# A change to a kernel

A Trainium2 kernel in raw Bass. Each change is traced through the code before it is run; then its result is given, and at the end why.

## The inputs

From the reference program:

~~~python
D_MODEL = 1024
BATCH = 1
SEQ = 512
DEPTH = 1
DEC_BATCH = 8
DEC_SEQ = 4
PAST_LEN = 2048
PAGE_SIZE = 128
H_A = 8
NOPE_DIM = 64
ROPE_DIM = 32
V_DIM = 64
Q_LORA = 768
KV_LORA = 256
MLA_THETA = 10000.0
H_B = 8
HD_B = 64
ROT_B = HD_B // 4
ROPE_THETA = 500000.0
DILATIONS = ((128, 1), (512, 4), (2048, 16))
WIN_MAX = 2048
BAND_BLOCK = 128
Q_BLOCK = 128
D_FF = -(-8 * D_MODEL // (3 * 256)) * 256
PLE_DIM = 256
EPS = 1e-6
NEG_INF = -1e30
B_WIDTH = H_B * HD_B
_A_END = Q_LORA + KV_LORA + ROPE_DIM
SPLIT_POINTS = (Q_LORA, Q_LORA + KV_LORA, _A_END, _A_END + B_WIDTH, _A_END + 2 * B_WIDTH)
IN_WIDTH = _A_END + 3 * B_WIDTH
MIX_WIDTH = H_A * V_DIM + H_B * HD_B
kernel_name = 'hybrid_mla_dilated_swa_decoder_step'
_drawn_inputs = setup_inputs
def setup_inputs(seed: int = 0) -> dict:
    key = jax.random.key(seed)
    keys = list(jax.random.split(key, 40))
    f32 = jnp.float32
    def nrm(shape, scale=1.0):
        return jax.random.normal(keys.pop(), shape, f32) * scale
    def gain(n):
        return 1.0 + 0.05 * jax.random.normal(keys.pop(), (DEPTH, n), f32)
    def dense(i, o):
        return nrm((DEPTH, i, o), i ** -0.5)
    n_pages = PAST_LEN // PAGE_SIZE
    n_used = DEC_BATCH * n_pages
    n_pool = n_used + max(1, n_used // 4)
    win_buf = min(WIN_MAX, PAST_LEN)
    page_table = jax.random.permutation(keys.pop(), n_pool)[:n_used].reshape(DEC_BATCH, n_pages).astype(jnp.int32)
    return {
        'x_prompt': nrm((BATCH, SEQ, D_MODEL)),
        'x_sample': nrm((DEC_BATCH, DEC_SEQ, D_MODEL)),
        'cache_latent': nrm((DEPTH, n_pool, PAGE_SIZE, KV_LORA)),
        'cache_krope': nrm((DEPTH, n_pool, PAGE_SIZE, ROPE_DIM)),
        'cache_swa_k': nrm((DEPTH, DEC_BATCH, win_buf, H_B, HD_B)),
        'cache_swa_v': nrm((DEPTH, DEC_BATCH, win_buf, H_B, HD_B)),
        'page_table': page_table,
        'p_prompt': nrm((DEPTH, BATCH, SEQ, PLE_DIM)),
        'p_sample': nrm((DEPTH, DEC_BATCH, DEC_SEQ, PLE_DIM)),
        'g_attn': gain(D_MODEL),
        'w_in': dense(D_MODEL, IN_WIDTH),
        'g_qa': gain(Q_LORA),
        'w_qb': dense(Q_LORA, H_A * (NOPE_DIM + ROPE_DIM)),
        'g_kva': gain(KV_LORA),
        'w_kvb': dense(KV_LORA, H_A * (NOPE_DIM + V_DIM)),
        'g_qn': gain(NOPE_DIM),
        'g_qr': gain(ROPE_DIM),
        'g_kn': gain(NOPE_DIM),
        'g_kr': gain(ROPE_DIM),
        'g_qs': gain(HD_B),
        'g_ks': gain(HD_B),
        'g_oa': gain(H_A * V_DIM),
        'g_ob': gain(B_WIDTH),
        'w_o': dense(MIX_WIDTH, D_MODEL),
        'g_ffn': gain(D_MODEL),
        'w_gate': dense(D_MODEL, D_FF),
        'w_up': dense(D_MODEL, D_FF),
        'w_down': dense(D_FF, D_MODEL),
        'g_ple': gain(D_MODEL),
        'w_ple_gate': dense(D_MODEL, D_MODEL),
        'b_ple_gate': nrm((DEPTH, D_MODEL), 0.02),
        'w_ple_proj': dense(PLE_DIM, D_MODEL),
    }
def setup_inputs(seed=0):
    import zlib
    import numpy as np
    out = dict(_drawn_inputs(seed))
    spreads = {}
    factors = {'g_qr': 5.034, 'g_kn': 2.971, 'g_ple': 8.0, 'b_ple_gate': 52.78}
    for name, (base, spread) in spreads.items():
        noise = np.random.default_rng([zlib.crc32(name.encode()), seed]).standard_normal(out[name].shape)
        drawn = base * np.exp(spread * noise) if base else spread * noise
        out[name] = __import__('jax').numpy.asarray(drawn.astype(out[name].dtype))
    for name, factor in factors.items():
        out[name] = (out[name] * factor).astype(out[name].dtype)
    return out
~~~

## The kernel

This version passes the check below. Parts that the changes do not touch are left out, as marked.

~~~python
from contextlib import ExitStack
import concourse.bass as bass
from concourse import mybir
F32 = mybir.dt.float32
F32R = mybir.dt.float32r
I32 = mybir.dt.int32
ACT = mybir.ActivationFunctionType
ALU = mybir.AluOpType
AX = mybir.AxisListType
MAX_ALL = bass.bass_isa.ReduceOp.max
P = 128
D = 1024
KD = D // P
NP_ = 512
NB, NQ = 8, 4
NS = NB * NQ
T = NP_ + NS
HT = T // 2
H = 8
NOPE, ROPE, HQ = 64, 32, 96
QL, KVL = 768, 256
KQ, KC = QL // P, KVL // P
DFF = 2816
KF = DFF // P
HD = 64
HP = H // 2
# ... lines 27 to 29 left out
EPS = 1e-6
NEG = -1e30
SC_A = HQ ** -0.5
SC_B = HD ** -0.5
NIN = 21
NU = 17
U_LAT, U_KR, U_QS, U_KS, U_VS, U_SP = 6, 8, 9, 13, 17, 23
# ... lines 37 to 50 left out
C_ONE, C_RS, C_RQ, C_ID, C_Z = (i * P for i in range(5))
C_MA = 5 * P
# ... lines 53 to 58 left out
C_MN = C_SQ + T
C_MX = C_MN + NB * 32
C_W, W_ROW = C_MN, 32
C_MW = C_MN + H * P
# ... lines 63 to 71 stand in the diff
W_DN = W_GU + 2 * HALVES[0]
W_GU2 = W_DN + KD
W_DN2 = W_GU2 + 2 * HALVES[1]
W_PL = W_DN2 + KD
def build(nc, x, cst, gains, win, wqb, wk, wv, wkt, wo, wgu, wdn, wdn2, wpl, plt, pgt, pgl, ck, cv, pt,
          y, o_lat, o_kr, o_ks, o_vs, o_ck, o_cv):
    with ExitStack() as ctx:
# ... lines 79 to 86 left out
        def sb(name, shape, dt=F32):
            n = 1
            for x in shape[1:]:
                n *= x
            return at(name, shape, room(n), dt)
        def sem(name):
            return ctx.enter_context(nc.semaphore(name))
        hT = sb("hT", [P, KD, T])
# ... lines 95 to 102 left out
        QN, QR = aT[:, 0:HP, :], uT[:, U_SP:U_SP + 2, :]
# ... lines 104 to 115 left out
        KN = kv2[:, 0:2048].rearrange("p (t n) -> p t n", n=512)
        vB = kv2[:, 2048:4096].rearrange("p (t n) -> p t n", n=512)
# ... lines 118 to 120 left out
        vNew = sb("vNew", [P, 512])
# ... lines 122 to 126 left out
        C = sb("C", [P, NC_])
        G = sb("G", [P, NG])
# ... lines 129 to 131 left out
        R = sb("R", [P, 2, T])
        tmp = sb("tmp", [P, 2, T])
# ... lines 134 to 142 left out
        ET = big[:, RING * PGW:RING * PGW + S_ALL].rearrange("p (t c) -> p t c", c=32)
        tf = tmp[:, :, :].rearrange("p a n -> p (a n)")
        qaAll = tf[:, 0:512].rearrange("p (b c) -> p b c", b=NB)
# ... lines 146 to 152 stand in the diff
        sNew = sb("sNew", [NS, 2, NB * 32])
        mNew = sb("mNew", [P, 2, NB])
        mr, m2, nm, den, rec = (sb(n, [P, 2]) for n in ("rowmax", "rowmax2", "negmax", "den", "recip"))
        mX = sb("mX", [P, 2, 4])
        warm = sb("warm", [P, 1])
        st = sb("st", [P, 3, 4, 2])
        ptab = sb("ptab", [1, NB * NPG], I32)
        ps = [ctx.enter_context(nc.psum_tensor(f"ps{i}", [P, 2, 512], F32)) for i in range(4)]
        s_x = [sem(f"x_in{k}") for k in range(KD // 2)]
        s_c, s_c2, s_g, s_wk, s_wkt, s_plt, s_pt = (sem(n) for n in (
            "const_in", "tables_in", "gains_in", "wkv_in", "wkt_in", "plt_in", "ptab_in"))
        w_in_ = [sem(f"w_in{i}") for i in range(2)]
        w_hi, w_lo = sem("w_hi"), sem("w_lo")
        n_tmp, n_hi, n_lo = sem("norm_tmp"), sem("norm_hi"), sem("norm_lo")
        h_tmp, h_hi, h_lo, pl_hi, pl_lo = (sem(n) for n in ("hid_tmp", "hid_hi", "hid_lo", "plt_hi", "plt_lo"))
        cq_hi, cq_lo = sem("cq_hi"), sem("cq_lo")
        wk_hi, wk_lo, p_hi, p_lo = (sem(n) for n in ("wk_hi", "wk_lo", "page_hi", "page_lo"))
        w_used = sem("unit_done")
        n_acc, n_clr = sem("squares_added"), sem("squares_cleared")
        n_rc, n_bc = sem("norm_reciprocal"), sem("norm_spread")
        n_sq, n_squ, n_rt, n_out, n_rot, n_nc, n_rope = (sem(n) for n in (
            "norm_sq", "norm_summed", "norm_root", "norm_out", "rot_mm", "rope_cos", "rope_out"))
        vs_mm, vs_ev, in_ev, qb_ev, k_mm, k_ev, v_mm, v_ev = (sem(n) for n in (
            "vs_mm", "vs_ev", "in_ev", "qb_ev", "k_mm", "k_ev", "v_mm", "v_ev"))
        tn_mm, tn_ev, kn_sq, kn_ss = (sem(n) for n in ("latnew_mm", "latnew_ev", "knew_sq", "knew_ssq"))
        n_rr, kn_q, kn_s = sem("rot_read"), sem("keys_sq"), sem("keys_summed")
        p_nr = sem("new_scores_read")
        a_s, a_sm, a_e, a_p, a_t, a_tc, a_pv, a_o, a_nm = (sem(n) for n in (
            "att_scores", "att_max", "att_exp", "att_recip_spread", "att_turned", "att_turned_sb", "att_pv", "att_out",
            "att_negmax"))
        dve = sem("dve_chain")
        p_read = sem("prep_read")
        p_qg, p_ab, p_all = (sem(n) for n in ("prep_qg", "prep_absorb_mm", "prep_all"))
        q_ab, p_new, p_nw, z_new, k_raw, k_sq, k_ss, k_rt = (sem(n) for n in (
            "queries_laid", "new_scores_mm", "new_scores", "new_rows_cleared", "kraw_mm", "kraw_sq", "kraw_ssq", "key_root"))
        m_sc, w_sc, m_sub, w_max, m_x, m_mx, m_nm, m_e, m_et = (sem(n) for n in (
            "mla_scores", "win_scores", "mla_scores_read", "win_scores_read", "rowmax_masked", "max_mm", "max_read",
            "exp", "exp_turned"))
        w_pv, m_pv, m_dn, m_rc, m_on, m_tt, w_o, m_o = (sem(n) for n in (
            "win_pv", "mla_pv", "den_mm", "den_recip", "out_scaled", "out_turned", "win_out", "mla_out"))
# ... lines 193 to 198 stand in the diff
        out_c, out_s, out_y = sem("copies_out"), sem("states_out"), sem("y_out")
        def cm(off, rows=slice(0, P), n=P):
            return C[rows, off:off + n]
        FULL, MID = slice(0, P), slice(NOPE, HQ)
        groups = []
        def group(tiles, gain, n=None, z=None, w=T, rope=None, split=None, acc=False, nr=2, wcol=None, late=False):
            groups.append(dict(src=tiles, dst=tiles, rows=FULL, n=n, gain=gain, z=z, w=w, rope=rope, split=split, acc=acc,
                               nr=nr, wcol=wcol, late=late))
            return len(groups) - 1
# ... lines 208 to 214 stand in the diff
        g_ks = [group([uT[:, U_KS + i, :]], G_KS, z=Z_64, rope=rope_b, wcol=C_W + (HP + i) * P) for i in range(HP)]
        g_cq = group([None] * KQ, None, z=Z_CQ, nr=0)
        g_qr = [group([QR[:, i, :]], G_QR, z=Z_32, rope=rope_a, nr=4, wcol=C_X + i * P) for i in range(2)]
        g_qn = [group([QN[:, i, :]], G_QN, z=Z_64, wcol=C_W + (HP + i) * P) for i in range(HP)]
        g_oa = group([aT[:, k, :] for k in range(HP)], G_OA, H * HD, split=(oHi, oLo))
        g_ob = group([aT[:, HP + k, :] for k in range(HP)], G_OB, H * HD, split=(oHi[:, HP:KD, :], oLo[:, HP:KD, :]))
        g_f = group([hT[:, k, :] for k in range(KD)], G_FFN, D, split=a_split, acc=True, late=True)
        g_p = group([hT[:, k, :] for k in range(KD)], G_PLE, D, split=a_split, acc=True, late=True)
        g_kn = [group([KN[:, i, :]], G_KN, z=Z_64, w=NP_, wcol=C_W + i * P) for i in range(HP)]
# ... lines 224 to 242 stand in the diff
            return ps[3 - g_qn.index(g) % 2] if g in g_qn else ps[2] if g == g_qr[1] else ps[3]
        def rot_pair(g):
            return ps[g_qr.index(g)] if g in g_qr else ps[3]
        def row_of(g):
            p, t = pack_of[g]
            return sum(groups[x]["nr"] for x in packs[p][:t])
        def sum_rows(p):
            if groups[packs[p][0]]["z"] is None:
                return FULL
            base = NOPE if p == P_KH else W_ROW
            return slice(base, base + sum(groups[g]["nr"] for g in packs[p]))
# ... lines 254 to 261 stand in the diff
        def norm_squares(g):
            for j in range(len(groups[g]["src"])):
                norm_square(g, j)
        def acc_square(g, j, m=0):
            if isinstance(m, int) and m + j < 2:
                nc.scalar.wait_ge(n_squ, sums_before[g])
            else:
                nc.scalar.wait_ge(n_acc, m + (accs_before[g] + j - 1))
            src = hT[:, bass.ds(m + j, 1), :].rearrange("p t n -> p (t n)")
            nc.scalar.activation(sq[:, j % 2, :], src, ACT.Square).then_inc(n_sq, 1)
        def acc_clear(g):
            nc.vector.memset(R[:, 1 - pack_of[g][0] % 2, :], 0.0).then_inc(n_clr, 1)
        def dve_accumulate(g, j, m=0):
            acc = R[:, 1 - pack_of[g][0] % 2, :]
            nc.vector.wait_ge(n_clr, [x for x in range(len(groups)) if groups[x]["acc"]].index(g) + 1)
            nc.vector.wait_ge(n_acc, m + (accs_before[g] + j))
            nc.vector.wait_ge(n_sq, m + (tiles_before[g] + j + 1))
# ... lines 279 to 284 stand in the diff
            nc.vector.wait_ge(n_hi, splits_before[g] + j + 1)
            nc.vector.scalar_tensor_tensor(out=aLo[:, j, :], in0=hT[:, j, :], scalar=G[:, gc:gc + 1], in1=aHi[:, j, :].bitcast(F32),
                                           op0=ALU.mult, op1=ALU.subtract).then_inc(n_lo, 1)
        def norm_root(p):
            g, w, rows = packs[p][-1], groups[packs[p][-1]]["w"], sum_rows(p)
            if p == P_KH:
                nc.scalar.wait_ge(kn_s, HP)
            else:
                nc.scalar.wait_ge(n_squ, sums_before[g + 1])
# ... lines 294 to 300 stand in the diff
        def act_hi(g):
# ... lines 302 to 308 stand in the diff
        def act_norm_split(p, between=None):
            if not groups[packs[p][0]]["acc"]:
                norm_squares(packs[p][0])
            norm_root(p)
            if between:
                between()
            act_hi(packs[p][0])
# ... lines 316 to 319 left out
            nc.vector.tensor_tensor(q["split"][1][:, j, :], tmp[:, k % 2, :], q["split"][0][:, j, :].bitcast(F32),
                                    ALU.subtract).then_inc(n_lo, 1)
        def act_weight(u, width, i=0):
            nc.scalar.wait_ge(w_in_[u % 2], i * 8 + 16 * (u // 2 + 1))
            if u >= 2:
                nc.scalar.wait_ge(w_used, i + (u - 1))
            nc.scalar.activation(wHi[:, u % 2, 0:width], ring[:, u % 2, 0:width], ACT.Copy).then_inc(w_hi, 1)
        def dve_weight(u, width, i=0):
            nc.vector.wait_ge(w_hi, i + (u + 1))
            nc.vector.tensor_tensor(wLo[:, u % 2, 0:width], ring[:, u % 2, 0:width], wHi[:, u % 2, 0:width].bitcast(F32),
                                    ALU.subtract).then_inc(w_lo, 1)
        def sum_ones(g):
            q, p = groups[g], pack_of[g][0]
            out = sum_rows(p)
            if q["z"] is None:
                return C[:, C_ONE:C_ONE + P]
            start = q["z"] + (15 - row_of(g) if q["nr"] else 0)
            return C[:, start:start + out.stop - out.start]
# ... lines 338 to 344 stand in the diff
                last = nc.tensor.matmul(ps[2][out, a, 0:hw], sum_ones(g), sq[:, k % 2, a * hw:(a + 1) * hw],
                                        start=(j == 0 and t == 0), stop=(j == len(q["src"]) - 1 and g == packs[p][-1]),
                                        skip_group_check=True)
            last.then_inc(n_squ, 1)
        def pe_norm(g):
            q, p = groups[g], pack_of[g][0]
            if q["acc"]:
                hw, out = q["w"] // 2, sum_rows(p)
                nc.tensor.wait_ge(n_rt, sums_free[p])
                nc.tensor.wait_ge(n_acc, accs_before[g + 1])
                for a in range(2):
                    last = nc.tensor.matmul(ps[2][out, a, 0:hw], sum_ones(g), R[:, 1 - p % 2, a * hw:(a + 1) * hw],
                                            start=True, stop=True)
                last.then_inc(n_squ, 1)
                return
            for j in range(len(q["src"])):
                pe_sum(g, j)
        def pe_spread(g):
            q, p = groups[g], pack_of[g][0]
            hw, src = q["w"] // 2, sum_rows(p)
            nc.tensor.wait_ge(n_rc, rt_no[p])
# ... lines 366 to 369 left out
        def pe_rot(g):
            q = groups[g]
            nc.tensor.wait_ge(n_out, out_no[g])
# ... lines 373 to 376 left out
        def pool_cos(g):
            q = groups[g]
            nc.gpsimd.wait_ge(n_out, out_no[g])
            if rope_no[g] > 1:
                nc.gpsimd.wait_ge(n_rope, rope_no[g] - 1)
            nc.gpsimd.tensor_tensor(tmp[:, 0, :], q["dst"][0], C[:, q["rope"][1]:q["rope"][1] + T],
                                    ALU.mult).then_inc(n_nc, 1)
# ... lines 384 to 388 left out
        def dve_recip(p):
            rows, w = sum_rows(p), groups[packs[p][-1]]["w"]
            nc.vector.wait_ge(n_rt, rt_no[p])
            nc.vector.reciprocal(R[rows, p % 2, 0:w], R[rows, p % 2, 0:w]).then_inc(n_rc, 1)
        def dve_scale(g, between=None):
            q, p = groups[g], pack_of[g][0]
            rows, w = q["rows"], q["w"]
            halves = lambda x: x.rearrange("p (a n) -> p a n", a=2)
            if q["z"] is None:
                nc.vector.wait_ge(n_rc, rt_no[p])
            else:
                nc.vector.wait_ge(n_bc, spread_no[g])
            for j, (src, dst) in enumerate(zip(q["src"], q["dst"])):
                gc = q["gain"] + (j if len(q["src"]) > 1 else 0)
                if q["split"]:
                    k = splits_before[g] + j
                    if k >= 2:
                        nc.vector.wait_ge(n_lo, k - 1)
                    nc.vector.scalar_tensor_tensor(out=tmp[:, k % 2, :], in0=src, scalar=G[rows, gc:gc + 1], in1=R[rows, p % 2, 0:w],
                                                   op0=ALU.mult, op1=ALU.mult).then_inc(n_tmp, 1)
                    if between and j in between:
                        between[j]()
                    if j >= 1:
                        dve_lo(g, j - 1)
                    continue
                last = nc.vector.scalar_tensor_tensor(out=halves(dst), in0=halves(src), scalar=G[rows, gc:gc + 1], in1=spread_pair(g)[rows, :, 0:w // 2],
                                                      op0=ALU.mult, op1=ALU.mult)
            if q["split"]:
                dve_lo(g, len(q["src"]) - 1)
                nc.vector.wait_ge(n_lo, splits_before[g + 1])
                nc.vector.sem_inc(n_out, 1)
            else:
                last.then_inc(n_out, 1)
        def dve_rope(g):
# ... lines 423 to 426 left out
            nc.vector.tensor_tensor(tmp[:, 1, :].rearrange("p (a n) -> p a n", a=2), rot_pair(g)[:, :, 0:HT],
                                    C[:, q["rope"][2]:q["rope"][2] + T].rearrange("p (a n) -> p a n", a=2),
                                    ALU.mult).then_inc(n_rr, 1)
            nc.vector.wait_ge(n_rr, i)
            nc.vector.wait_ge(n_nc, i)
            nc.vector.tensor_tensor(q["dst"][0], tmp[:, 0, :], tmp[:, 1, :], ALU.add).then_inc(n_rope, 1)
        def dve_norm_split(p, between=None):
            dve_recip(p)
            dve_scale(packs[p][0], between)
# ... lines 436 to 450 left out
        def sp_weight(u, src, i=0):
            if u >= 2:
                nc.sync.wait_ge(w_lo, i + (u - 1))
            nc.sync.dma_start(ring[:, u % 2, 0:src.shape[-1]], src).then_inc(w_in_[u % 2], 16)
# ... lines 455 to 472 left out
        W_WIDE, QB_WIDE, PL_WIDE = KD * P, KQ * P, (KD + 2) * P
        DN_WIDE = tuple(n * P for n in HALVES)
# ... lines 475 to 487 stand in the diff
            sp.dma_start(ptab[:, :], pt).then_inc(s_pt, 16)
            for u in range(2, NIN):
                sp_weight(W_IN + u, win[u])
            for u in range(NQT):
                sp_weight(W_QB + u, wqb[u])
# ... lines 493 to 499 left out
            def load_pages(b, ts):
                for t in ts:
                    s = (b * NPG + t) % RING
                    sp.dma_start(pgT[:, s, :], pgt[page_number(b, t), :, :].rearrange("a p n -> p (a n)")).then_inc(pg_in[s], 16)
            def load_latent(b):
                for t in range(NPG):
                    sp.dma_start(pgL[:, t, :], pgl[page_number(b, t, True), :, :].rearrange("a p n -> p (a n)")).then_inc(pl_in, 16)
            def load_win_k(b):
                sp.dma_start(cK, ck[b, :, :, PAST - W_TAIL:PAST].rearrange("c p n -> p c n")).then_inc(ck_in, 16)
            def load_win_v(b):
                sp.dma_start(cV[:, 3:NTW, :], cv[b, PAST - REC:PAST, :].rearrange("(j p) n -> p j n", p=P)).then_inc(cv_in, 16)
                for u in range(3):
                    old = cv[b, u * P * 4:(u + 1) * P * 4, :].rearrange("(g r) n -> g r n", r=16)
                    sp.dma_start(cV[:, u, :], old[:, 0:4, :]).then_inc(cv_in, 16)
            sp.wait_ge(s_pt, 16)
            sp.wait_ge(w_used, W_QB + NQT)
            load_pages(0, range(11))
            sp.wait_ge(a_pv, 2 * H)
            sp.wait_ge(out_s, 80)
            sp.dma_start(wkT, wkt).then_inc(s_wkt, 16)
            sp.wait_ge(p_new, 1)
            load_latent(0)
            sp.wait_ge(a_pv, 4 * H)
            load_win_k(0)
            sp.wait_ge(a_o, H)
            sp.wait_ge(out_s, 80)
            sp.wait_ge(p_nw, 1)
# ... lines 527 to 529 left out
            for b in range(1, NB):
                sp.wait_ge(m_sc, b)
                load_pages(b, range(RING - NPG, NPG))
                sp.wait_ge(w_sc, b)
# ... lines 534 to 536 left out
                sp.wait_ge(m_pv, b)
                load_latent(b)
                sp.wait_ge(w_pv, b)
# ... lines 540 to 542 left out
            sp.wait_ge(w_pv, NB)
            sp.dma_start(plT, plt).then_inc(s_plt, 16)
# ... lines 545 to 549 left out
            for m in range(KD):
                sp.wait_ge(pl_ev[m % 2], m // 2 + 1)
                sp.dma_start(y[m], hT[:, m, :]).then_inc(out_y, 16)
            sp.wait_ge(out_y, 16 * KD)
        @block.gpsimd
        def _(pool):
# ... lines 556 to 560 left out
            def copy_v(b, z):
                pool.dma_start(o_cv[b, z * HALF:(z + 1) * HALF, :],
                               cv[b, NQ + z * HALF:NQ + (z + 1) * HALF, :]).then_inc(out_c, 16)
# ... lines 564 to 569 stand in the diff
                if k == 3:
                    pool.wait_ge(s_c2, 16)
                    pool_cos(g_kr)
            for g in g_qs + g_ks + g_qr:
                pool_cos(g)
            pool.wait_ge(n_rope, rope_no[g_ks[-1]])
# ... lines 576 to 578 left out
            pool.wait_ge(vs_ev, 5)
            pool.dma_start(o_vs.rearrange("(t p) n -> p t n", p=P), vB).then_inc(out_s, 16)
            pool.dma_start(o_cv[:, PAST - NQ:PAST, :].rearrange("b q n -> b (q n)"),
                           vNew[0:NS, :]).then_inc(out_s, 16)
# ... lines 583 to 588 left out
                    pool.wait_ge(w_used, W_GU + 14 * (b - 4) + 3 * k + 1)
                    (copy_v if k % 2 else copy_k)(b, k // 2)
            pool.wait_ge(out_c, 16 * 4 * NB)
# ... lines 592 to 599 stand in the diff
                act.wait_ge(k_ev, n + 1)
                if n >= 2:
                    act.wait_ge(kn_s, n - 1)
                act.activation(QR[:, n % 2, 0:NP_], KN[:, n, :], ACT.Square).then_inc(kn_q, 1)
# ... lines 604 to 617 stand in the diff
            in_tile_of = [u for d in sorted(in_dst) for u in in_dst[d]]
            in_square = {D_KR: (g_kr, 0), D_LAT: (g_lat, 0), D_LAT + 1: (g_lat, 1)}
            in_square.update({D_QS + i: (g, 0) for i, g in enumerate(g_qs + g_ks)})
            act.wait_ge(z_new, 2)
            for d in range(D_CQ):
                act.wait_ge(w_used, W_IN + d + 1)
                act.activation(uT[:, in_tile_of[d], :].rearrange("p (a n) -> p a n", a=2), ps[d % 2][:, :, 0:HT],
                               ACT.Copy).then_inc(in_ev, 1)
# ... lines 626 to 631 left out
            for d in range(D_CQ, NIN):
                j = d - D_CQ
                k = sums_before[g_cq] + j
                act.wait_ge(w_used, W_IN + d + 1)
                act.wait_ge(n_squ, k - 1)
                act.activation(sq[:, k % 2, :].rearrange("p (a n) -> p a n", a=2), ps[d % 2][:, :, 0:HT], ACT.Square).then_inc(n_sq, 1)
                act.activation(cqHi[:, j, :].rearrange("p (a n) -> p a n", a=2), ps[d % 2][:, :, 0:HT], ACT.Copy,
                               scale=G[:, G_QA + j:G_QA + j + 1]).then_inc(cq_hi, 1)
# ... lines 640 to 642 left out
            for h in range(NQT):
                act.wait_ge(w_used, W_QB + h + 1)
                act.activation((QR[:, h, :] if h < 2 else QN[:, h - 2, :]).rearrange("p (a n) -> p a n", a=2),
                               ps[(NIN + h) % 2][:, :, 0:HT], ACT.Copy).then_inc(qb_ev, 1)
# ... lines 647 to 650 left out
            for t in range(2):
                act.wait_ge(v_mm, t + 1)
                act.activation(vA[:, t, :], ps[1][:, t, :], ACT.Copy).then_inc(v_ev, 1)
            norm_root(P_QH)
            for t in range(2, 4):
                act.wait_ge(v_mm, t + 1)
                act.activation(vA[:, t, :], ps[0][:, t - 2, :], ACT.Copy).then_inc(v_ev, 1)
            act.wait_ge(v_mm, 5)
            act.wait_ge(n_rope, rope_no[g_ks[-1]])
            act.activation(tmp[0:NS, 1, 0:512], ps[3][0:NS, 0, :], ACT.Square).then_inc(kn_sq, 1)
            act.wait_ge(tn_mm, 1)
            act.activation(latNew[0:NS, :], ps[3][0:NS, 1, 0:KVL], ACT.Copy).then_inc(tn_ev, 1)
            act.wait_ge(kn_ss, 1)
            act.activation(rkN[:, :], rkN[:, :], ACT.Sqrt, scale=1.0 / NOPE, bias=G[0:NS, G_EPS:G_EPS + 1]).then_inc(k_rt, 1)
# ... lines 665 to 696 left out
            def key_root(b):
                act.wait_ge(k_ss, (b + 1) * NPG)
                act.activation(ssq[:, b % 2, :], ssq[:, b % 2, :], ACT.Sqrt, scale=1.0 / NOPE,
                               bias=G[:, G_EPS:G_EPS + 1]).then_inc(k_rt, 1)
# ... lines 701 to 705 left out
            def scaled(b):
# ... lines 707 to 746 left out
            def act_ffn(w0, wd, tiles, width, before, after):
                def gate_up(f, j, nxt):
# ... lines 749 to 754 left out
                    act.activation(dst, sq[:, j, :], ACT.Copy).then_inc(h_hi, 1)
# ... lines 756 to 788 left out
            act.activation(plHi[:, :, :], plT, ACT.Copy).then_inc(pl_hi, 1)
            act_weight(W_PL + 1, PL_WIDE)
            norm_root(P_P)
            def act_ple(m, j, more):
                act.wait_ge(pl_rs, m + (j + 1))
                act.activation(tmp[:, j, :], tmp[:, j, :], ACT.Sigmoid, bias=G[:, bass.ds(m + (B_PLE + j), 1)]).then_inc(pl_act, 1)
# ... lines 795 to 798 left out
                    act_ple(m, j, True)
            for j in range(2):
                act_ple(KD - 2, j, False)
# ... lines 802 to 809 stand in the diff
                if d - 2 >= D_CQ:
                    pe.wait_ge(cq_lo, d - 1 - D_CQ)
                mm3(W_IN + d, P, ps[d % 2], FULL, a_split, step=1 if d == 0 else 0, mid=pe_mid.get(d)).then_inc(w_used, 1)
            def query(h):
# ... lines 814 to 818 left out
                mm3(W_QB + h, P, ps[d % 2], FULL, (cqHi, cqLo), nk=KQ, step=0 if h else 1, parts=cq_lo,
                    mid=pe_mid.get(d)).then_inc(w_used, 1)
            def vs_turn(t):
# ... lines 822 to 825 left out
                else:
                    pe.wait_ge(vs_ev, t - 1)
# ... lines 828 to 830 left out
            def keys(n):
                if n < 2:
                    pe.wait_ge(vs_ev, n + 4)
                    pe.wait_ge(n_out, out_no[g_lat])
# ... lines 835 to 837 left out
                for k in range(KC):
                    last = mm(ps[3][:, (n + 1) % 2, :], wK[:, k, n * P:(n + 1) * P], uT[:, U_LAT + k, 0:NP_],
                              start=(k == 0), stop=(k == KC - 1))
                last.then_inc(k_mm, 1)
# ... lines 842 to 849 stand in the diff
                              stop=(n == HP - 1), skip_group_check=True)
                last.then_inc(kn_s, 1)
            def key_spread(n):
                pe.wait_ge(k_ev, HP)
                pe.wait_ge(n_out, out_no[g_kn[n]] - 1)
                pe_spread(g_kn[n])
            heads_b = g_qs + g_ks
            def b_spread(i):
                if i == 0:
                    pe.wait_ge(n_out, out_no[g_kn[-1]])
                elif i == 1:
                    pe.wait_ge(n_out, out_no[heads_b[0]])
# ... lines 862 to 864 left out
            def b_rot(i):
                if i + 1 < len(heads_b):
                    pe.wait_ge(n_out, out_no[heads_b[i + 1]])
                else:
                    pe.wait_ge(n_rr, rope_no[heads_b[i - 1]])
# ... lines 870 to 875 stand in the diff
                pe_spread(g_lat)
            def kr_rot():
                pe.wait_ge(n_out, out_no[g_lat])
                pe_rot(g_kr)
            def each(*steps):
                def run():
                    for f, *x in steps:
                        f(*x)
# ... lines 884 to 897 stand in the diff
                            24: each((pe_sum, g_qn[0])), 25: each((pe_sum, g_qn[1]))})
            for d in range(NIN + NQT):
                in_tile(d) if d < NIN else query(d - NIN)
                if d in pe_post:
                    pe_post[d]()
            def values_of(t):
                n = P if t < 4 else NS
                out = ps[1][:, t, :] if t < 2 else ps[0][:, t - 2, :] if t < 4 else ps[3][0:NS, 0, :]
                for k in range(KC):
                    last = mm(out, uT[:, U_LAT + k, t * P:t * P + n], (wV if t < 4 else wK)[:, k, :],
                              start=(k == 0), stop=(k == KC - 1))
                last.then_inc(v_mm, 1)
            pe_sum(g_qn[2])
# ... lines 911 to 916 stand in the diff
            values_of(3)
            pe.wait_ge(n_rr, rope_no[g_ks[-1]])
            values_of(4)
            for k in range(KC):
                last = pe.transpose(ps[3][0:NS, 1, k * P:(k + 1) * P], uT[:, U_LAT + k, NP_:T], cm(C_ID))
# ... lines 922 to 931 left out
            pe.wait_ge(n_out, out_no[g_qn[0]])
            pe_spread(g_qn[2])
            pe.wait_ge(n_out, out_no[g_qn[1]])
            pe_spread(g_qn[3])
            pe.wait_ge(n_rope, len(turning))
            pe.wait_ge(n_out, out_no[g_qn[3]])
# ... lines 938 to 1109 left out
            for m in range(KD):
                if m >= 2:
                    pe.wait_ge(wo_ev, m - 1)
                mm3(W_O + m, P, ps[m % 2], FULL, o_split, step=0 if m else splits_before[g_oa] + 1).then_inc(w_used, 1)
            def pe_ffn(w0, wd, tiles, before):
                def gate_up(f, j, step=0):
                    pe.wait_ge(gu_ev[j], f + before // 2)
                    for z in range(2):
                        if before and j == 0:
                            pe.wait_ge(dn_ev[z], KD // 2)
                        mm3(w0 + 2 * j + z, P, ps[2 * j + z], FULL, a_split, i=f * 4, step=0 if z else step).then_inc(w_used, 1)
                        if step and not z:
                            pe_norm(g_f)
                if not before:
                    gate_up(0, 0, splits_before[g_f] + 1)
                    pe.wait_ge(n_rt, rt_no[P_F])
# ... lines 1126 to 1148 left out
            pe.wait_ge(n_rt, rt_no[P_P])
            ple(0, 1)
            with pe.Fori(1, KD // 2) as m:
                for j in range(2):
                    ple(m, j)
        @block.vector
# ... lines 1155 to 1165 stand in the diff
                v.wait_ge(cq_hi, j + 1)
                v.scalar_tensor_tensor(out=cqLo[:, j, :].rearrange("p (a n) -> p a n", a=2), in0=ps[(D_CQ + j) % 2][:, :, 0:HT],
                                       scalar=G[:, G_QA + j:G_QA + j + 1],
                                       in1=cqHi[:, j, :].rearrange("p (a n) -> p a n", a=2).bitcast(F32),
                                       op0=ALU.mult, op1=ALU.subtract).then_inc(cq_lo, 1)
            heads_b = g_qs + g_ks
# ... lines 1172 to 1178 stand in the diff
                if d == 7:
                    v.wait_ge(s_c2, 16)
                if d in dve_mid:
# ... lines 1182 to 1192 left out
            v.tensor_reduce(rkN[:, :], tmp[0:NS, 1, 0:512].rearrange("p (h d) -> p h d", h=H), AX.X, ALU.add).then_inc(kn_ss, 1)
# ... lines 1194 to 1417 left out
            def ple(m, j, more):
                v.wait_ge(n_rc, rt_no[P_P])
                v.wait_ge(w_used, m + (W_PL + j + 1))
                v.tensor_tensor(tmp[:, j, :].rearrange("p (a n) -> p a n", a=2), ps[2 * j][:, :, 0:HT],
                                R[:, P_P % 2, :].rearrange("p (a n) -> p a n", a=2), ALU.mult).then_inc(pl_rs, 1)
# ... lines 1423 to 1425 left out
                v.tensor_tensor(o2, ps[2 * j + 1][:, :, 0:HT], t2, ALU.mult).then_inc(pl_mul, 1)
# ... lines 1427 to 1430 left out
                v.tensor_tensor(h2, o2, h2, ALU.add).then_inc(pl_ev[j], 1)
# ... lines 1432 to 1436 left out
def constants():
    import numpy as np
    c = np.zeros((P, NC_), np.float32)
    i = np.arange(P)
    c[:, C_ONE:C_ONE + P] = 1
    c[:64, Z_64 + 15] = c[64:, Z_64 + 16] = 1 / HD
# ... lines 1443 to 1448 stand in the diff
    c[W_ROW:W_ROW + 8, C_X:C_X + 2 * P] = np.arange(8)[:, None] == np.arange(2 * P)[None] // 32
    c[:, C_ID:C_ID + P] = np.eye(P)
# ... lines 1451 to 1479 left out
    for b in range(NB):
        same = (np.arange(NS)[:, None] // NQ == b)
        dist = q[None] - np.arange(NS)[:, None] % NQ
        c[:NS, C_MN + b * 32:C_MN + (b + 1) * 32] = np.tile(np.where(same & (dist >= 0), 0, NEG), (1, H))
        c[:NS, C_MX + b * 32:C_MX + (b + 1) * 32] = np.tile(np.where(same, multiplicity(dist) * SC_B, NEG), (1, H))
    return c
def kernel(**inputs):
# ... lines 1487 to 1505 left out
    gains = np.zeros((P, NG), np.float32)
    for name, col in (("g_attn", G_ATT), ("g_ffn", G_FFN), ("g_ple", G_PLE), ("b_ple_gate", B_PLE), ("g_qa", G_QA),
                      ("g_kva", G_KVA), ("g_oa", G_OA), ("g_ob", G_OB)):
        g = a[name][0].reshape(-1, P).T
        gains[:, col:col + g.shape[1]] = g
    for name, col in (("g_qn", G_QN), ("g_kn", G_KN), ("g_qr", G_QR), ("g_kr", G_KR)):
# ... lines 1512 to 1518 stand in the diff
    order = np.concatenate([old[4:].ravel(), old[:4].T.ravel(), np.arange(PAST - REC, PAST)])
    tok = lambda p, s: np.concatenate([p.reshape(NP_, -1), s.reshape(NS, -1)])
    arr = dict(
        x=feat(tok(a["x_prompt"], a["x_sample"])),
        cst=constants(),
        gains=gains,
        win=np.stack([tiles(w_in[:, c], P) for c in in_cols]),
# ... lines 1526 to 1558 left out
    sp, ss = rows(o["o_ks"].transpose(1, 0, 2), 512)
# ... lines 1560 to 1566 left out
~~~

## The check

Each version is built for the chip and then run in the instruction-level simulator with its race detector on. The run must end, and the outputs must be finite and agree with the reference within bounds. A version can fail by a data race, a semaphore race, a deadlock, NaN or inf, wrong values, a read of memory that it has not written, or a refusal by the build. The simulator fills memory that was never written with NaN and refuses most reads of bytes that still belong to an earlier tile.

## Change 1, to the kernel above

~~~diff
--- before.py
+++ after.py
@@ -63,9 +63,11 @@
 C_DH = C_MW + NTW * 32
 C_M8 = C_DH + P
 C_X = C_M8 + 8
-NC_ = C_X + 2 * P
-G_ATT, G_FFN, G_PLE, B_PLE, G_QA, G_KVA, G_QN, G_KN, G_QS, G_KS, G_OA, G_OB, G_EPS, G_QR, G_KR, G_EPS2, NG = (
-    0, 8, 16, 24, 32, 38, 40, 41, 42, 43, 44, 48, 52, 53, 54, 55, 56)
+C_E1 = C_X + 2 * P
+C_E2 = C_E1 + 16
+NC_ = C_E2 + 16
+G_ATT, G_FFN, G_PLE, B_PLE, G_QA, G_KVA, G_QN, G_KN, G_QS, G_KS, G_OA, G_OB, G_EPS, G_QR, G_KR, G_EPS2, G_EPS3, NG = (
+    0, 8, 16, 24, 32, 38, 40, 41, 42, 43, 44, 48, 52, 53, 54, 55, 56, 57)
 W_IN, W_QB = 0, NIN
 W_O = W_QB + NQT
 W_GU = W_O + KD
@@ -146,7 +148,9 @@
         dg = tf[:, 512:1024].rearrange("p (a z n) -> p a z n", a=2, z=2)
         oAbs = tf[:, 512:1024].rearrange("p (c h n) -> p c h n", c=KC, h=H)
         S, E, RK = C[:, C_CS:C_CS + S_ALL], C[:, C_CS + S_ALL:C_CS + 2 * S_ALL], C[:, C_CS + 2 * S_ALL:C_CS + 2 * S_ALL + 512]
-        qg = sb("qg", [P, HP, NS])
+        qg = E[:, 0:HP * NS].rearrange("p (c n) -> p c n", c=HP)
+        xs = sb("xs", [P, T])
+        rT = sb("rT", [P, 5])
         ssq = sb("ssq", [P, 2, P])
         rkN = sb("rkN", [NS, H])
         tN = C[0:NS, C_CS + 2 * S_ALL:C_CS + 2 * S_ALL + 512].rearrange("p (a n) -> p a n", a=2)
@@ -193,6 +197,7 @@
         pg_in = [sem(f"page_in{i}") for i in range(RING)]
         pl_in, ck_in, cv_in = sem("pages_in"), sem("ck_in"), sem("cv_in")
         oa_mm, oa_ev = sem("oa_mm"), sem("oa_ev")
+        x_sq, x_acc, x_mm, x_rt, x_rc = (sem(n) for n in ("x_squares", "x_added", "x_mean", "x_root", "x_recip"))
         wo_ev, gu_act, pl_act, pl_mul = (sem(n) for n in ("wo_ev", "silu", "ple_gate", "ple_gated"))
         g_rs, u_rs, pl_rs = (sem(n) for n in ("gate_scaled", "up_scaled", "ple_scaled"))
         gu_ev, dn_ev, pl_ev = ([sem(f"{n}{j}") for j in range(2)] for n in ("gateup_ev", "down_ev", "ple_ev"))
@@ -208,7 +213,7 @@
         a_split = (aHi, aLo)
         o_split = (oHi, oLo)
         rope_a, rope_b = (C_RQ, C_CQ, C_SQ), (C_RS, C_CS, C_SS)
-        g_x = group([hT[:, k, :] for k in range(KD)], G_ATT, D, split=a_split)
+        g_x = group([hT[:, k, :] for k in range(KD)], G_ATT, D, split=a_split, late=True)
         g_kr = group([uT[:, U_KR, :]], G_KR, z=Z_32, rope=rope_a, nr=4, wcol=C_X)
         g_lat = group([uT[:, U_LAT + k, :] for k in range(KC)], G_KVA, z=Z_LAT, wcol=C_W + 2 * P)
         g_qs = [group([uT[:, U_QS + i, :]], G_QS, z=Z_64, rope=rope_b, wcol=C_W + i * P) for i in range(HP)]
@@ -224,19 +229,19 @@
         packs = [[g_x], [g_kr, g_lat], g_qs + g_ks, [g_cq] + g_qr + g_qn, g_kn, [g_oa], [g_ob], [g_f], [g_p]]
         P_X, P_IN, P_S, P_QH, P_KH, P_OA, P_OB, P_F, P_P = range(len(packs))
         pack_of = {g: (p, t) for p, gs in enumerate(packs) for t, g in enumerate(gs)}
-        roots = [P_X, P_IN, P_KH, P_S, P_QH, P_OA, P_OB, P_F, P_P]
+        roots = [P_IN, P_KH, P_S, P_QH, P_OA, P_OB, P_F, P_P]
         rt_no = {p: i + 1 for i, p in enumerate(roots)}
-        sums_free = {P_X: 0, P_IN: rt_no[P_X], P_KH: rt_no[P_X], P_S: rt_no[P_IN], P_QH: rt_no[P_S], P_OA: rt_no[P_QH],
+        sums_free = {P_IN: 0, P_KH: 0, P_S: rt_no[P_IN], P_QH: rt_no[P_S], P_OA: rt_no[P_QH],
                      P_OB: rt_no[P_OA], P_F: rt_no[P_OB], P_P: rt_no[P_F]}
-        scaled = [g_x, g_kr, g_lat] + g_kn + g_qs + g_ks + g_qr + g_qn + [g_oa, g_ob, g_f, g_p]
+        scaled = [g_kr, g_lat] + g_kn + g_qs + g_ks + g_qr + g_qn + [g_oa, g_ob, g_f, g_p]
         out_no = {g: i + 1 for i, g in enumerate(scaled)}
-        root_free = {P_S: out_no[g_x], P_KH: out_no[g_x], P_QH: out_no[g_lat], P_OA: out_no[g_qn[-1]], P_OB: out_no[g_ks[-1]],
+        root_free = {P_QH: out_no[g_lat], P_OA: out_no[g_qn[-1]], P_OB: out_no[g_ks[-1]],
                      P_F: out_no[g_oa], P_P: out_no[g_ob]}
         spread_no = {g: i + 1 for i, g in enumerate(g for g in scaled if groups[g]["z"] is not None)}
         turning = [g_kr] + g_qs + g_ks + g_qr
         rope_no = {g: i + 1 for i, g in enumerate(turning)}
-        tiles_before = [sum(len(g["src"]) for g in groups[:i]) for i in range(len(groups) + 1)]
-        sums_before = [sum(1 if g["acc"] else len(g["src"]) for g in groups[:i]) for i in range(len(groups) + 1)]
+        tiles_before = [sum(len(g["src"]) for g in groups[1:i]) for i in range(len(groups) + 1)]
+        sums_before = [sum(1 if g["acc"] else len(g["src"]) for g in groups[1:i]) for i in range(len(groups) + 1)]
         accs_before = [sum(len(g["src"]) for g in groups[:i] if g["acc"]) for i in range(len(groups) + 1)]
         splits_before = [sum(len(g["src"]) for g in groups[:i] if g["split"]) for i in range(len(groups) + 1)]
         def spread_pair(g):
@@ -254,8 +259,6 @@
         def norm_square(g, j=0):
             q = groups[g]
             k = sums_before[g] + j
-            if g == g_x and j % 2 == 0:
-                nc.scalar.wait_ge(s_x[j // 2], 16)
             if k >= 2:
                 nc.scalar.wait_ge(n_squ, k - 1)
             nc.scalar.activation(sq[:, k % 2, 0:q["w"]], q["src"][j], ACT.Square).then_inc(n_sq, 1)
@@ -279,6 +282,8 @@
             nc.vector.tensor_tensor(acc, sq[:, j % 2, :], acc, ALU.add).then_inc(n_acc, 1)
         def raw_hi(g, j):
             gc = groups[g]["gain"] + j
+            if g == g_x:
+                nc.scalar.wait_ge(s_x[j // 2], 16)
             nc.scalar.activation(aHi[:, j, :], hT[:, j, :], ACT.Copy, scale=G[:, gc:gc + 1]).then_inc(n_hi, 1)
         def raw_lo(g, j):
             gc = groups[g]["gain"] + j
@@ -294,7 +299,7 @@
             if p in root_free:
                 nc.scalar.wait_ge(n_out, root_free[p])
             scale = 1.0 / groups[g]["n"] if groups[g]["n"] else 1.0
-            eps = G_EPS2 if p == P_QH else G_EPS
+            eps = {P_IN: G_EPS2, P_S: G_EPS2, P_QH: G_EPS3}.get(p, G_EPS)
             nc.scalar.activation(R[rows, p % 2, 0:w].rearrange("p (a n) -> p a n", a=2),
                                  ps[2][rows, :, 0:w // 2], ACT.Sqrt, scale=scale,
                                  bias=G[rows, eps:eps + 1]).then_inc(n_rt, 1)
@@ -302,7 +307,7 @@
             q = groups[g]
             for j in range(len(q["src"])):
                 k = splits_before[g] + j
-                nc.scalar.wait_ge(n_tmp, k + 1)
+                nc.scalar.wait_ge(n_tmp, k + 1 - KD)
                 nc.scalar.activation(q["split"][0][:, j, :], tmp[:, k % 2, :], ACT.Copy).then_inc(n_hi, 1)
         def sqrt_table():
             nc.scalar.activation(warm[:, :], G[:, G_EPS:G_EPS + 1], ACT.Sqrt)
@@ -338,7 +343,7 @@
         def pe_sum(g, j=0):
             q, (p, t) = groups[g], pack_of[g]
             hw, out, k = q["w"] // 2, sum_rows(p), tiles_before[g] + j
-            if t == 0 and j == 0 and p != P_X:
+            if t == 0 and j == 0 and sums_free[p]:
                 nc.tensor.wait_ge(n_rt, sums_free[p])
             nc.tensor.wait_ge(n_sq, k + 1)
             for a in range(2):
@@ -475,13 +480,13 @@
         block = ctx.enter_context(nc.Block())
         @block.sync
         def _(sp):
+            sp.dma_start(G[:, :], gains).then_inc(s_g, 16)
             sp.dma_start(hT[:, 0:2, :], x[:, 0:2, :]).then_inc(s_x[0], 16)
-            sp.dma_start(G[:, :], gains).then_inc(s_g, 16)
-            sp.dma_start(C[:, 0:C_MA], cst[:, 0:C_MA]).then_inc(s_c, 16)
+            sp_weight(W_IN, win[0])
             for k in range(1, KD // 2):
                 sp.dma_start(hT[:, 2 * k:2 * k + 2, :], x[:, 2 * k:2 * k + 2, :]).then_inc(s_x[k], 16)
-            for u in range(2):
-                sp_weight(W_IN + u, win[u])
+            sp_weight(W_IN + 1, win[1])
+            sp.dma_start(C[:, 0:C_MA], cst[:, 0:C_MA]).then_inc(s_c, 16)
             sp.dma_start(C[:, C_MA:], cst[:, C_MA:]).then_inc(s_c2, 16)
             sp.dma_start(wK[:, :, :], wk).then_inc(s_wk, 16)
             sp.dma_start(wV[:, :, :], wv).then_inc(s_wk, 16)
@@ -564,6 +569,16 @@
             pool.memset(vNew[:, :], 0.0).then_inc(z_new, 1)
             pool.memset(latNew[:, :], 0.0).then_inc(z_new, 1)
             pool.wait_ge(z_new, 2)
+            pool.wait_ge(s_x[0], 16)
+            pool.tensor_tensor(xs[:, :], hT[:, 0, :], hT[:, 0, :], ALU.mult).then_inc(x_acc, 1)
+            for k in range(1, KD):
+                pool.wait_ge(s_x[k // 2], 16)
+                if k >= 3:
+                    pool.wait_ge(x_acc, k - 1)
+                pool.tensor_tensor(tmp[:, k % 2, :], hT[:, k, :], hT[:, k, :], ALU.mult).then_inc(x_sq, 1)
+                pool.wait_ge(x_sq, k)
+                pool.wait_ge(x_acc, k)
+                pool.tensor_tensor(xs[:, :], xs[:, :], tmp[:, k % 2, :], ALU.add).then_inc(x_acc, 1)
             for k in range(8):
                 pool.wait_ge(w_used, 2 * k + 1)
                 copy_k(k // 2, k % 2)
@@ -592,8 +607,11 @@
         @block.scalar
         def _(act):
             act.wait_ge(s_g, 16)
-            act.wait_ge(s_c, 16)
-            act_norm_split(P_X, lambda: (act_weight(0, W_WIDE), act_weight(1, W_WIDE)))
+            for j in range(KD):
+                raw_hi(g_x, j)
+                if j == 1:
+                    act_weight(0, W_WIDE)
+            act_weight(1, W_WIDE)
             def key_copy(n):
                 act.wait_ge(k_mm, n + 1)
                 act.activation(KN[:, n, :], ps[3][:, (n + 1) % 2, :], ACT.Copy).then_inc(k_ev, 1)
@@ -604,14 +622,21 @@
             def vs_copy(t):
                 act.wait_ge(vs_mm, t + 1)
                 n = P if t < 4 else NS
-                act.activation(vB[:, t, :] if t < 4 else vNew[0:NS, :], ps[3][0:n, t % 2, :], ACT.Copy).then_inc(vs_ev, 1)
+                act.wait_ge(x_rc, 1)
+                act.activation(vB[:, t, :] if t < 4 else vNew[0:NS, :], ps[3][0:n, t % 2, :], ACT.Copy,
+                               scale=rT[0:n, t:t + 1]).then_inc(vs_ev, 1)
+            def x_root():
+                act.wait_ge(x_mm, 1)
+                act.activation(rT[:, 0:4], ps[3][:, 0, 496:500], ACT.Sqrt, scale=1.0 / D, bias=G[:, G_EPS:G_EPS + 1])
+                act.activation(rT[0:NS, 4:5], ps[3][0:NS, 0, 500:501], ACT.Sqrt, scale=1.0 / D,
+                               bias=G[0:NS, G_EPS:G_EPS + 1]).then_inc(x_rt, 1)
             def two_keys(n):
                 key_copy(n)
                 key_copy(n + 1)
             def two_vs(t):
                 vs_copy(t)
                 vs_copy(t + 1)
-            act_post = {3: lambda: norm_root(P_IN), 7: lambda: two_vs(0), 8: lambda: two_vs(2), 9: lambda: vs_copy(4),
+            act_post = {3: lambda: norm_root(P_IN), 4: x_root, 7: lambda: two_vs(0), 8: lambda: two_vs(2), 9: lambda: vs_copy(4),
                         10: lambda: two_keys(0), 11: lambda: two_keys(2), 12: lambda: norm_root(P_KH), D_CQ: lambda: norm_root(P_S)}
             in_dst = {D_KR: [U_KR], D_LAT: [U_LAT, U_LAT + 1], D_VS: [U_VS + i for i in range(HP)],
                       D_QS: [U_QS + i for i in range(HP)], D_KS: [U_KS + i for i in range(HP)]}
@@ -802,8 +827,20 @@
         @block.tensor
         def _(pe):
             mm = nc.tensor.matmul
-            pe.wait_ge(s_c, 16)
-            pe_norm(g_x)
+            def x_sum(p):
+                out = sum_rows(p)
+                start = C_E2 if p == P_QH else C_E1
+                pe.wait_ge(s_c2, 16)
+                pe.wait_ge(x_acc, KD)
+                for a in range(2):
+                    mm(ps[2][out, a, 0:HT], C[:, start:start + out.stop - out.start], xs[:, a * HT:(a + 1) * HT],
+                       start=False, stop=False, skip_group_check=True)
+            def x_mean():
+                pe.wait_ge(x_acc, KD)
+                for t in range(5):
+                    n = P if t < 4 else NS
+                    last = mm(ps[3][0:n, 0, 496 + t:497 + t], xs[:, t * P:t * P + n], C[:, C_ONE:C_ONE + 1], start=True, stop=True)
+                last.then_inc(x_mm, 1)
             def in_tile(d):
                 if d >= 2:
                     pe.wait_ge(in_ev, min(d - 1, D_CQ))
@@ -842,8 +879,6 @@
             def key_sum(n):
                 g = g_kn[n]
                 out, hw = sum_rows(P_KH), NP_ // 2
-                if n == 0:
-                    pe.wait_ge(n_rt, sums_free[P_KH])
                 pe.wait_ge(kn_q, n + 1)
                 for a in range(2):
                     last = mm(ps[2][out, a, 0:hw], sum_ones(g), QR[:, n % 2, a * hw:(a + 1) * hw], start=(n == 0),
@@ -870,6 +905,7 @@
                 pe_rot(heads_b[i])
             def kr_spread():
                 pe.wait_ge(s_c2, 16)
+                pe.wait_ge(x_rt, 1)
                 pe_spread(g_kr)
             def lat_spread():
                 pe.wait_ge(n_out, out_no[g_kr])
@@ -884,14 +920,14 @@
                 return run
             pe_mid = {7: kr_rot, 14: each((key_spread, 1)), 15: each((key_spread, 3)), 17: each((b_spread, 0))}
             pe_mid.update({18 + i: each((b_rot, i)) for i in range(8)})
-            pe_post = {1: each((pe_sum, g_kr)), 2: each((pe_sum, g_lat, 0)), 3: each((pe_sum, g_lat, 1)), 5: kr_spread, 6: lat_spread,
+            pe_post = {1: each((pe.wait_ge, s_c, 16), (pe_sum, g_kr)), 2: each((pe_sum, g_lat, 0)), 3: each((x_sum, P_IN), (pe_sum, g_lat, 1)), 4: x_mean, 5: kr_spread, 6: lat_spread,
                        7: each((vs_turn, 0), (vs_turn, 1)),
                        8: each((pe_sum, g_qs[0]), (vs_turn, 2), (vs_turn, 3)), 9: each((pe_sum, g_qs[1]), (vs_turn, 4)),
                        10: each((pe_sum, g_qs[2]), (keys, 0), (keys, 1)),
                        11: each((pe_sum, g_qs[3]), (key_sum, 0), (key_sum, 1), (keys, 2), (keys, 3)),
                        12: each((pe_sum, g_ks[0]), (key_sum, 2), (key_sum, 3)),
                        13: each((pe_sum, g_ks[1]), (key_spread, 0)), 14: each((pe_sum, g_ks[2]), (key_spread, 2)),
-                       15: each((pe_sum, g_ks[3]))}
+                       15: each((x_sum, P_S), (pe_sum, g_ks[3]))}
             pe_post.update({16: each((pe_sum, g_cq, 0))})
             pe_post.update({17 + i: each((pe_sum, g_cq, 1 + i), (b_spread, 1 + i)) for i in range(5)})
             pe_post.update({22: each((pe_sum, g_qr[0]), (b_spread, 6)), 23: each((pe_sum, g_qr[1]), (b_spread, 7)),
@@ -911,6 +947,7 @@
             pe.wait_ge(qb_ev, NQT - 1)
             values_of(0)
             values_of(1)
+            x_sum(P_QH)
             pe_sum(g_qn[3])
             pe.wait_ge(qb_ev, NQT)
             values_of(2)
@@ -1155,11 +1192,17 @@
         def _(v):
             for used in (h_tmp, pl_mul):
                 v.sem_inc(used, FIRST)
-            for k in range(KD // 2):
-                v.wait_ge(s_x[k], 16)
             v.wait_ge(s_g, 16)
-            v.wait_ge(s_c, 16)
-            dve_norm_split(P_X, {1: lambda: dve_weight(0, W_WIDE), 4: lambda: dve_weight(1, W_WIDE)})
+            for j in range(KD):
+                v.wait_ge(s_x[j // 2], 16)
+                raw_lo(g_x, j)
+                if j == 1:
+                    dve_weight(0, W_WIDE)
+            dve_weight(1, W_WIDE)
+            def x_recip():
+                v.wait_ge(x_rt, 1)
+                v.reciprocal(rT[:, 0:4], rT[:, 0:4])
+                v.reciprocal(rT[0:NS, 4:5], rT[0:NS, 4:5]).then_inc(x_rc, 1)
             def key_scale(n):
                 dve_scale(g_kn[n])
             def cq_rest(j):
@@ -1172,7 +1215,7 @@
             dve_mid = {7: lambda: dve_rope(g_kr), 14: lambda: key_scale(1), 15: lambda: key_scale(3),
                        17: lambda: dve_scale(heads_b[0])}
             dve_mid.update({18 + i: (lambda i=i: dve_rope(heads_b[i])) for i in range(8)})
-            dve_post = {3: lambda: dve_recip(P_IN), 5: lambda: dve_scale(g_kr), 6: lambda: dve_scale(g_lat),
+            dve_post = {3: lambda: dve_recip(P_IN), 4: x_recip, 5: lambda: dve_scale(g_kr), 6: lambda: dve_scale(g_lat),
                         12: lambda: dve_recip(P_KH), 13: lambda: key_scale(0), 14: lambda: key_scale(2), 15: lambda: dve_recip(P_S)}
             dve_post.update({17 + i: (lambda i=i: dve_scale(heads_b[1 + i])) for i in range(7)})
             for d in range(NIN + NQT):
@@ -1443,6 +1486,8 @@
     for j in range(4):
         c[32 * j:32 * j + 32, Z_32 + 15 + j] = 1 / ROPE
     c[:, Z_CQ:Z_CQ + 32] = EPS / QL
+    c[:, C_E1:C_E1 + 16] = EPS / D
+    c[:, C_E2:C_E2 + 16] = EPS * EPS / D
     c[:, Z_LAT + 15:Z_LAT + 17] = 1 / KVL
     c[W_ROW:W_ROW + 16, C_W:C_W + H * P] = np.arange(16)[:, None] == np.arange(H * P)[None] // 64
     c[NOPE:NOPE + 8, C_W:C_W + HP * P] = np.arange(8)[:, None] == np.arange(HP * P)[None] // 64
@@ -1512,7 +1557,7 @@
         gains[:, col] = np.tile(a[name][0], P // a[name].shape[-1])
     for name, col in (("g_qs", G_QS), ("g_ks", G_KS)):
         gains[:HD, col] = gains[HD:, col] = a[name][0]
-    gains[:, G_EPS], gains[:, G_EPS2] = EPS, EPS * EPS
+    gains[:, G_EPS], gains[:, G_EPS2], gains[:, G_EPS3] = EPS, EPS * EPS, EPS * EPS * EPS
     lat = a["cache_latent"][0]
     ck = a["cache_swa_k"][0].reshape(NB, PAST, HP, P)
     old = np.arange(PAST - REC).reshape(STR, 16).T
~~~

### Trace

1. Hunks in order.
 - Constants: C grows by C_E1 and C_E2 (16 columns each), G by G_EPS3.
 - `qg` becomes a view of E inside C; new tiles `xs` [P,544] and `rT` [P,5]; five new semaphores x_sq, x_acc, x_mm, x_rt, x_rc.
 - g_x becomes late and leaves roots, sums_free, scaled, root_free, tiles_before and sums_before.
 - norm_square loses its s_x wait and raw_hi gains one; eps is chosen per pack; act_hi waits `k + 1 - KD`; pe_sum waits only if sums_free is nonzero.
 - SP loads are reordered. Pool accumulates x² in xs through tmp. ACT runs raw_hi for g_x; vs_copy scales by rT; x_root is new.
 - PE gets x_sum (ps[2]) and x_mean (ps[3] bank 0, columns 496..500); key_sum loses a wait; kr_spread gains x_rt.
 - DVE runs raw_lo and x_recip. The host fills the new constants.

2. Algebra: does dropping the row factor r=1/sqrt(ms+eps) keep each output? A norm of r·u equals u/sqrt(mean u² + eps·ms + eps²). `c[:, C_E1:...] = EPS / D` contracted with xs over 128 partitions gives eps·ms, and bias G_EPS2 gives eps². That matches P_IN and P_S. For queries the extra term is eps·(mean u² + eps·ms + eps²): Z_CQ gives the first, C_E2 the second, G_EPS3 the third. P_KH starts from the normalised latent, so G_EPS stays. Values of the window branch are not normalised, hence `scale=rT[0:n, t:t+1]`, with tokens on partitions after the turn. All five consumers are covered.

3. Widths: P_IN has 4+2=6 rows, P_S 8×2=16, P_QH 0+8+8=16; each is at most the 16 columns of C_E1 or C_E2. Rows begin at partition 32; P_KH begins at 64.

4. Accumulation flags: x_sum uses `start=False`. In P_IN, pe_sum(g_kr) at pe_post[1] opened both banks; x_sum sits at 3, before the last pe_sum. In P_S the opening is at 8 and x_sum at 15, before ks[3]. In P_QH g_cq opened at 16 and x_sum precedes qn[3]. P_KH starts at 11 in the same banks but partitions 64 up; the Trainium skill states that on trn2 the clear covers only the quadrants written. No partial sum is lost, and each root waits for the n_squ of a later matmul; matmuls complete in order.

5. Pool loop. k=0: xs written, x_acc=1. k=1: tmp[1] written, x_sq=1, waits x_sq≥1 and x_acc≥1, add gives 2. k=2: tmp[0], add gives 3. k=3 rewrites tmp[1] after x_acc≥2, which is the add of k=1. k=7 waits x_acc≥6, the add of k=5, and ends at 8=KD. All increments come from Pool alone. Each chunk waits s_x[k//2].

6. Does another engine use tmp then? DVE's P_X scaling was its former user and is gone. The next writers are pool_cos(g_kr) and dve_rope at d=7, both behind kr_spread, which waits x_rt, behind x_mm, behind `x_acc, KD`. Ordered.

7. ps[3] bank 0: x_mean is its first use, at pe_post[4]. Five single matmuls with start=True clear bits, not data. Columns 496..499 are written on 128 partitions and column 500 on 32; x_root reads exactly those. PE's next write there is kr_spread, behind `x_rt, 1`. Could the first x_root activation still be reading, as only the second increments? ScalarE is strict FIFO by the Trainium skill, and the increment fires on completion of the second, so the first has finished. The same holds for the two reciprocals, which touch disjoint columns of rT.

8. Constants in time: x_mean reads C_ONE and pe_sum(g_kr) reads Z_32. PE waits s_c in pe_post[1]; s_c2 precedes x_sum. in_tile(0) and in_tile(1) show no use of C. ACT's biases come from G, after s_g. DVE waits s_c2 at d=7 before its table read.

9. Counts: n_rt loses one, and rt_no starts at P_IN=1. n_out loses g_x, and out_no starts at g_kr=1. n_sq and n_squ lose 8; tiles_before and sums_before skip group 0, so parity is unchanged. norm_root(P_IN) waits n_squ 3: kr, lat, lat. n_tmp is now first raised by g_oa, where k=8, and act_hi waits 8+1-8=1. n_hi and n_lo still count g_x, from raw_hi and raw_lo, so splits_before stays right. Any literal in an omitted line cannot be read here.

10. Removed root_free for P_S and P_KH: they guarded R[0], full rows, of g_x. R[0] now has no earlier user, and packs 2 and 4 hold disjoint rows 32–47 and 64–71. key_sum's removed wait guarded ps[2] from P_X, equally gone.

11. Deadlock: ACT does raw_hi 0 and 1, weight 0, raw_hi 2–7, weight 1; DVE follows in that order. SP issues all the needed loads before any w_lo wait. At d=3 ACT waits for PE's sum, which waits for Pool, which waits only for z_new, s_x and its own earlier x_sq and x_acc. At d=4 PE needs in_ev 3, already given, then posts x_mm; DVE's x_recip follows; vs_copy at 7 needs x_rc. No cycle.

12. `qg` on E: the writer and readers of qg lie in omitted lines. Its 128 columns lie in the area of C starting at C_CS, which held tables. Visible code shows tN and RK sharing the area; qg needs the scaled QN, and dve_rope waits n_nc for Pool's table reads. Batch scores that fill E need the absorbed queries made from qg. The remaining order is unseen.

13. Space: +2176 for xs, +20 for rT, +132 for C and G, −512 for qg: about 1.8 KiB more; the total cannot be formed. Operand rules: Pool touches only SBUF, ACT and DVE outputs in `x_root` and `x_recip` are fp32, and x_mean multiplies fp32 by fp32.

14. Weighing: no printed fault was found. The riskiest new access is x_mean's borrowed columns of ps[3], closed by `pe.wait_ge(x_rt, 1)` in kr_spread; the qg alias remains the unseen risk. The forecast is a pass.

Verdict before the run: it passes the check (chance of passing: 75 in 100).

### Result

The version passed the check. It also gave the right result on a Trainium2 chip.

## Why change 1 passed

A near version failed with a data race:

~~~text
PsumBankConflict: PSUM bank conflict (core 0): PE WRITE(ps3) and the earlier Activation READ(ps3) both use PSUM bank 6, partitions 0-31, and nothing orders them: the earlier instruction is Activation instruction #26 and engine PE is only synchronized with Activation instructions through #22.
Prior Instruction I-3093 : ACT Activation out=[dt.float32@rT_84_set+4:[[5, 32], [1, 1]]] in=[dt.float32@ps3_set+500:[[1024, 32], [1, 1]], dt.float32@G_70_set+52:[[57, 32], [1, 1]], 0.0009765625, 0] func=ActivationFunctionType.Sqrt  update:S[x_root]++1
[cut]
~~~

From that version to this one:

~~~diff
--- before.py
+++ after.py
@@ -906,4 +906,5 @@
             def kr_spread():
                 pe.wait_ge(s_c2, 16)
+                pe.wait_ge(x_rt, 1)
                 pe_spread(g_kr)
             def lat_spread():
~~~

The change borrows five columns of PSUM for the token means. `x_mean` writes `ps[3][0:n, 0, 496 + t:497 + t]`, `x_root` reads them on the scalar engine, and PE's next write there is `pe_spread(g_kr)`, since `spread_pair` gives `ps[3]` for that group. It holds because `kr_spread` first runs `pe.wait_ge(x_rt, 1)`, and the increment of `x_rt` sits on the second of the two square roots.

The near version lacks only that line. Its message names the pair's read: the activation `out=...rT_84_set+4`, `in=...ps3_set+500`, with `S[x_root]++1`, instruction #26, against a PE write of ps3 in bank 6, partitions 0-31. PE knew of scalar instructions only through #22. The write is likely the spread of `g_kr`. Its other waits do not cover this read: `in_tile(5)` asks `in_ev` for 4, the copy of d=3, and `n_rc` follows `norm_root(P_IN)`, placed after d=3, while `x_root` comes after d=4.

The rule is the message's, and the Trainium skill states it too: two engines on one bank and quadrant need an order even where their bytes differ. This version ran right on a chip; no chip run of the near version is shown.

The trace in hindsight. Step 7 decided it: the loan of bank 0 of `ps[3]` ends at `x_rt`, and step 14 named the same access and line as the riskiest, which is the line the near version lacks. Step 12 rested on left-out lines for the order of `qg` against E, and step 9 on unseen literals; the pass settles both for the checker, and the chip's right result agrees.

To carry over. When a change borrows PSUM columns of a bank that another step soon rewrites, check that the writing engine is ordered behind the last reader, as here by a wait on the semaphore which that reader raises, because a wait on an earlier instruction of the reader's engine does not cover it.
